# A change to a kernel

A Trainium2 kernel in raw Bass. Each change is traced through the code before it is run; then its result is given, and at the end why.

## The inputs

From the reference program:

~~~python
D_MODEL = 1024
BATCH = 1
SEQ = 256
DEPTH = 2
PLE_DIM = 256
HEAD_DIM = 128
MIX_WIDTH = D_MODEL
N_HEADS_A = MIX_WIDTH // (2 * HEAD_DIM)
A_QK_DIM = HEAD_DIM // 2
A_V_DIM = HEAD_DIM
N_HEADS_B = MIX_WIDTH // (2 * HEAD_DIM)
N_HEADS_C = MIX_WIDTH // HEAD_DIM
ROPE_THETA = 500000.0
ROPE_FRACTION = 4
QBLK = 128
DILATED_PATTERNS = ((128, 1), (512, 4), (2048, 16))
FORGET_BIAS_INIT = 2.0
RMS_EPS = 1e-6
N_EVEN = (DEPTH + 1) // 2
N_ODD = DEPTH // 2
A_QK_WIDTH = N_HEADS_A * 2 * A_QK_DIM
A_V_WIDTH = N_HEADS_A * A_V_DIM
B_WIDTH = N_HEADS_B * HEAD_DIM
EVEN_IN = 2 * A_QK_WIDTH + A_V_WIDTH + 3 * B_WIDTH + N_HEADS_B + MIX_WIDTH
ODD_IN = 4 * MIX_WIDTH
GRID_W = 64
CTX_LEN = 256
HEAD_DIM_2 = 64
A_HEADS = (D_MODEL // HEAD_DIM_2) // 2
A_KV_HEADS = 2
A_WIDTH = A_HEADS * HEAD_DIM_2
B_HEADS = (D_MODEL // HEAD_DIM_2) // 2
B_WIDTH_2 = B_HEADS * HEAD_DIM_2
DECAY_LORA = 64
ICLR_LORA = 64
GATE_LORA = 128
C_HEADS = D_MODEL // HEAD_DIM_2
C_KV_HEADS = 4
def setup_inputs(seed=0):
    out = dict(first_inputs(seed))
    for name, value in second_inputs(seed + 1).items():
        if name != "x":
            out[name + "_2"] = value
    return out
def setup_inputs(seed=0):
    import zlib
    import numpy as np
    out = dict(_drawn_inputs(seed))
    spreads = {}
    factors = {'norm_g': 4.308,
     'b_forget': 64.0,
     'qn_a': 8.0,
     'kn_a': 8.0,
     'qn_b': 8.0,
     'kn_b': 8.0,
     'lam_q1': 8.0,
     'lam_q2': 2.767,
     'subln_g': 8.0,
     'qn_c': 8.0,
     'kn_c': 8.0,
     'b_mod_2': 11.476,
     'q_gain_2': 64.0,
     'k_gain_2': 64.0,
     'rwkv_w2_2': 5.659,
     'rwkv_a0_2': 3.381,
     'rwkv_a2_2': 2.744,
     'rwkv_k_k_2': 64.0,
     'rwkv_k_a_2': 59.576,
     'rwkv_gn_w_2': 64.0,
     'rwkv_gn_b_2': 64.0,
     'sink_2': 177.449,
     'ctx_2': 5.187,
     'c_ctx_2': 5.608,
     'ffn_in_2': 4.73,
     'ffn_out_2': 4.756,
     'rwkv_r_k_2': 8.0,
     'odd_w_in_2': 8.0,
     'odd_w_out_2': 8.0}
    for name, (base, spread) in spreads.items():
        noise = np.random.default_rng([zlib.crc32(name.encode()), seed]).standard_normal(out[name].shape)
        drawn = base * np.exp(spread * noise) if base else spread * noise
        out[name] = __import__('jax').numpy.asarray(drawn.astype(out[name].dtype))
    for name, factor in factors.items():
        out[name] = (out[name] * factor).astype(out[name].dtype)
    return out
~~~

## The kernel

This version passes the check below. Parts that the changes do not touch are left out, as marked.

~~~python
from contextlib import ExitStack
import numpy as np
import concourse.bass as bass
from concourse import mybir
ALU = mybir.AluOpType
ACT = mybir.ActivationFunctionType
F32 = mybir.dt.float32
F32R = mybir.dt.float32r
I32 = mybir.dt.int32
AX_X = mybir.AxisListType.X
P = 128
D = 1024
KC = D // P
SEQ = 256
CTX = 256
TOK = SEQ + CTX
COLS = 256
TILE = KC * COLS
RING = 3
BANKS = 8
SPLITS = 2
LAST_SPLITS = 5
EARLY = 3
# ... lines 24 to 30 stand in the diff
D_FF = 2816
FFC = D_FF // P
C = 64
EPS = 1e-6
GN_EPS = 64e-5
LAM_INIT = 0.8 - 0.6 * float(np.exp(0.0))
MASKED = -1e30
# ... lines 38 to 48 left out
def const_tables():
# ... lines 50 to 90 left out
    win = np.where((np.abs(dist) <= 128) & (k >= 128), 0.0, MASKED)
# ... lines 92 to 101 left out
    for direction in range(2):
        later, earlier = (b, a) if direction == 0 else (a, b)
# ... lines 104 to 137 left out
    at, out = 0, {}
# ... lines 139 to 143 left out
    for layer in range(2):
# ... lines 145 to 173 left out
        self.slot, self.taken = 0, 0
# ... lines 175 to 187 left out
    halves = [("v", tile, m, j) for j, tile in enumerate(mixer["v"]) for m in range(2)]
# ... lines 189 to 201 left out
        for what, later in (("rope", 12), ("stat", 10), ("root", 11), ("square", 9)):
# ... lines 203 to 223 left out
def blend_order(layer):
    if layer == 0:
        main = [("half", 0), ("values", 0)] + [("half", n) for n in range(1, 20)]
        evicted = [0, 2, 3, 4, 5, 9, 10, 11, 12]
        places = (("rope", 3), ("stat", 1), ("root", 2), ("square", 0))
        pairs = [6 + n for n in range(12)] + [18, 19, 20]
    else:
        main = [("values", 0)] + [("half", n) for n in range(10)]
# ... lines 232 to 248 stand in the diff
                if layer and i in OUT_SPLIT_AFTER:
                    yield "out_weight", OUT_SPLIT_AFTER.index(i)
class Step:
    def __init__(self, flat, tok, gain, dim, scale, rope):
        self.flat, self.tok, self.gain, self.dim, self.scale, self.rope = flat, tok, gain, dim, scale, rope
def weight_order():
# ... lines 255 to 265 left out
        for kind, tile, m, _ in mixer_halves(layer):
# ... lines 267 to 282 left out
    quiet = lambda *a, **k: None
    names = "start norm barrier recurrence store".split()
    schedule(dict(blend=blend, project=project, project_parts=project_parts, mixer=mixer, leave=leave, ffn=ffn, **{n: quiet for n in names}))
    return order
# ... lines 287 to 297 stand in the diff
    def __init__(self, kind, tile, m, k0, nk, c):
        self.kind, self.tile, self.m, self.k0, self.nk, self.c = kind, tile, m, k0, nk, c
def ffn_halves(order, n):
    halves = []
    for at, (name, which, j) in enumerate(order):
# ... lines 303 to 310 left out
    halves = []
    for name, j in BLENDS[layer]:
        at = order.index((name, 0, j))
# ... lines 314 to 323 left out
    at = order.index((name, 0, 0))
# ... lines 325 to 333 left out
        self.seen = {}
    def __call__(self, name, more):
        before = self.seen.get(name, 0)
        self.seen[name] = before + more
        return before
def build(nc, ins, out):
    order = weight_order()
    with ExitStack() as ctx:
        def sb(name, shape, dt=F32, stack=ctx):
            return stack.enter_context(nc.sbuf_tensor(name, shape, dt))
        sems = {}
        def sem(name):
            if name not in sems:
                sems[name] = ctx.enter_context(nc.semaphore(name))
            return sems[name]
        psum = [ctx.enter_context(nc.psum_tensor(f"bank{b}", [P, 512], F32)) for b in range(BANKS)]
        bank_full = [sem(f"bank_full{b}") for b in range(BANKS)]
        bank_free = [sem(f"bank_free{b}") for b in range(BANKS)]
        slot_loaded = [sem(f"slot_loaded{r}") for r in range(RING)]
        x = sb("x", [P, KC, TOK])
        with ExitStack() as own:
            hn = sb("hn", [P, KC, TOK], F32, own)
        w_hi = sb("w_hi", [P, SPLITS, KC, P], F32R)
# ... lines 357 to 376 left out
        def const(name):
# ... lines 378 to 383 left out
        def phase(name, shapes, stack=None):
            if stack is not None:
                return {n: sb(f"{name}_{n}", s, dt, stack) for n, (s, dt) in shapes.items()}
            with ExitStack() as own:
                return phase(name, shapes, own)
        f = lambda *s: ([P, *s], F32)
        parts_of_x, parts_of_w = ([P, KC, TOK], F32R), ([P, SPLITS, KC, P], F32R)
# ... lines 391 to 399 left out
        with ExitStack() as stack:
            common = phase("mix", {"const": f(two_n), "small": f(s2_n), "o": f(KC, TOK)}, stack)
            ph3 = phase("rec", {"r": f(4, TOK), "k": f(4, TOK), "v": f(4, TOK), "lora": f(3, TOK), "temps": f(8, TOK),
                                "own": f(4, 2 * TOK), "more": f(8, TOK), "bt1": f(4, TOK),
                                "vt": f(4, 512), "total": f(2, 2, 4, 4)})
            ph2 = phase("mix_in", {"before": f(15, TOK), "x_hi": parts_of_x, "x_lo": parts_of_x, "w_hi": parts_of_w, "w_lo": parts_of_w,
                                   "q": f(4, TOK), "k": f(1, TOK), "v": f(4, P), "pT": f(2, 512)})
            ph2["p"] = hn[:, 0:6, :]
            mixed = [ph2]
# ... lines 409 to 417 stand in the diff
        ph5 = phase("ffn", {n: ([P, k, TOK], F32R) for n, k in (("x_hi", KC), ("x_lo", KC), ("h_hi", FFC), ("h_lo", FFC))})
        chunks_of = phase("ffn_in", {"below": f(2 * KC + FFC, TOK), "scaled": f(KC, TOK)})
        ffn_gate, ffn_hidden = sq2, rs2
        squares = [sq2[:, 0, :], sq2[:, 1, :], rs2[:, 0, :], rs2[:, 1, :]]
        halves_of = [ffn_halves(order, n) for n in range(4)]
        parts_of = [blend_halves(order, layer) for layer in range(2)]
# ... lines 424 to 434 left out
        def mixed_half(layer):
            return lambda n: (mixed[layer]["w_hi"][:, n % SPLITS], mixed[layer]["w_lo"][:, n % SPLITS])
# ... lines 437 to 657 left out
        def recurrence_order():
            sums, products = decays(0)
            rates = [("rates", w, 0, (m,)) for w in ("w2", "a2") for m in range(4)]
            late = [("vt", 2), ("vt", 3), ("bonus", 1), ("vt", 0), ("vt", 1), *rates, ("bonus_in", 0), *sums[0], ("bonus", 0),
# ... lines 662 to 725 left out
        def _(pe):
            turns, tally = Turns(), Tally()
            tile_no = [0]
# ... lines 729 to 734 left out
            def take_bank():
                b, use = turns.next()
                if use:
                    pe.wait_ge(bank_free[b], use)
                return psum[b], bank_full[b]
# ... lines 740 to 750 left out
            def release_tile(product=None):
                done_tiles[0] += 1
                last_product[0] = turns.n - 1 if product is None else product
            def first(mm):
                if done_tiles[0]:
                    mm.then_inc(sem("tile_used"), done_tiles[0])
                    done_tiles[0] = 0
# ... lines 758 to 767 left out
            def second_sums():
                sum_part(KC - 2, 1, KC)
                sum_part(KC - 1, 1, KC + 1)
            def last_banks():
                (lead, lead_full), (later, later_full), (second, second_full) = (take_bank() for _ in range(3))
                to = [[lead[:, 0:SEQ], later[:, 0:SEQ]], [second[:, 0:SEQ], later[:, SEQ:TOK]]]
# ... lines 774 to 789 left out
            def keep_busy(bank, times=WARM):
                for _ in range(times):
                    pe.matmul(bank[:, 0:3 * P], ident, base[:, 0:3 * P], start=True, stop=True)
            def norm(kind, which, tok, summed):
# ... lines 794 to 798 left out
                for kc in range(KC):
                    pe.wait_ge(sem("squares"), n + kc + 1)
                    mm = pe.matmul(bank[:, 0:tok], ones, hn[:, kc, 0:tok], start=kc == 0, stop=kc == KC - 1)
                mm.then_inc(full, 1)
            def wait_normed(kc, later=0):
                pe.wait_ge(sem("normed"), tally.seen.get("normed", 0) - KC * (1 + later) + kc + 1)
# ... lines 805 to 810 stand in the diff
                    pe.wait_ge(sem("w_split"), b_w + c + 1)
                    tile_no[0] = h.tile + 1
                    if h.m == 1:
                        release_tile()
                    bank, full = take_bank()
                    high, low = window_half(c)
# ... lines 817 to 819 left out
                    for kc in range(KC):
                        if c == KC - 1 and kc == KC - 2:
                            sum_squares(KC - 2, [slice(0, tok)])
                        hi, lo = (part[:, kc, :] for part in window_out)
# ... lines 824 to 827 left out
                        if kc == 0 and c > 0:
                            mm.then_inc(sem("w_used"), 1)
# ... lines 830 to 833 left out
            def begin_out(c):
# ... lines 835 to 837 left out
                pe.wait_ge(sem("w_split"), out_base[0] + c + 1)
# ... lines 839 to 842 left out
            def out_part(bank, c, kc, tok):
                high, low = mixed_half(0)(c)
                if c == 0:
                    pe.wait_ge(sem("o_split"), out_base[1] + kc + 1)
                hi, lo = ph2["x_hi"][:, kc, 0:tok], ph2["x_lo"][:, kc, 0:tok]
# ... lines 848 to 851 left out
                if c > 0 and kc == (OUT_FIRST if c < OUT_BEGUN else 0):
                    mm.then_inc(sem("w_used"), 1)
                return pe.matmul(bank[:, 0:tok], low[:, kc, :], hi, start=False, stop=kc == KC - 1)
            out_base = []
            def project_parts(tok):
# ... lines 857 to 870 left out
                def enter(c):
                    h = parts_out[c]
                    pe.wait_ge(sem("w_split"), out_base[0] + c + 1)
# ... lines 874 to 876 left out
                def products(c, t, kc, begins):
                    high, low = mixed_half(0)(c)
                    bank = to[c - KC + 2][t]
                    hi, lo = ph2["x_hi"][:, kc, halves[t]], ph2["x_lo"][:, kc, halves[t]]
# ... lines 881 to 884 left out
                    if kc == 0 and t == c - KC + 2:
                        mm.then_inc(sem("w_used"), 1)
# ... lines 887 to 906 left out
            def rates(w, hf, ms):
                taken = [take_bank() for d in range(2)]
# ... lines 909 to 916 left out
            def blend(layer):
                halves, units = parts_of[layer], blend_units(layer)
                b_w = tally("w_split", len(halves))
                steps = blend_steps(layer)
                norms, scores = head_norms(steps), attention_pairs(units)
                b_r = tally("heads_roped", sum(st.rope is not None for st in steps))
                held = {}
                def feature(what, *how):
                    if what == "rates":
# ... lines 926 to 952 stand in the diff
                    tile_no[0] = h.tile + 1
                    if (h is halves[-1] or halves[n + 1].tile != h.tile):
                        release_tile()
                    bank, full = take_bank()
                    held[h.kind, h.c] = (turns.n - 1) % BANKS, (turns.n - 1) // BANKS
                    high, low = mixed_half(layer)(n)
                    for kc in range(KC):
                        wait_normed(kc)
                        hi, lo = mixed[layer]["x_hi"][:, kc, :], mixed[layer]["x_lo"][:, kc, :]
                        mm = pe.matmul(bank[:, :], high[:, kc, :], hi, start=kc == 0, stop=False)
                        if kc == 0:
                            first(mm)
                        mm = pe.matmul(bank[:, :], high[:, kc, :], lo, start=False, stop=False)
                        if kc == 0 and n > 0:
                            mm.then_inc(sem("w_used"), 1)
                        mm = pe.matmul(bank[:, :], low[:, kc, :], hi, start=False, stop=kc == KC - 1)
                    mm.then_inc(full, 1)
# ... lines 970 to 994 stand in the diff
                        if layer:
                            values()
                    elif what in ("stat", "rope"):
# ... lines 998 to 1065 left out
            def attention_pairs(us):
# ... lines 1067 to 1069 left out
                def step(i):
                    if i < n:
                        two = us[2 * i:2 * i + 2]
                        taken = [take_bank() for _ in two]
# ... lines 1074 to 1109 left out
            def mixer(layer):
# ... lines 1111 to 1113 left out
                taken = {}
# ... lines 1115 to 1159 left out
            def leave(layer):
# ... lines 1161 to 1190 left out
                for c in range(KC):
# ... lines 1192 to 1206 left out
                    if c >= 2:
                        sum_squares(c - 2, token_parts(SEQ, layer))
                for c in (KC - 2, KC - 1):
                    sum_squares(c, token_parts(SEQ, layer))
            def ffn(layer, which, tok):
                halves = halves_of[2 * layer + which]
                b_h, b_w = tally("hidden", FFC), tally("w_split", len(halves))
# ... lines 1214 to 1220 stand in the diff
                taken = [take_bank() for _ in range(2)]
                def enter(n):
                    if n == 2:
                        taken.append(take_bank())
                    pe.wait_ge(sem("w_split"), b_w + n + 1)
                    tile_no[0] = halves[n].tile + 1
                    if n == 1:
                        release_tile()
                def chunk(n, t, cols, kc):
                    begins, ends = t == 0 and kc == 0, cols.stop == tok and kc == KC - 1
                    if begins:
                        enter(n)
                    bank, full = taken[n]
                    hi, lo = ph5["x_hi"][:, kc, cols], ph5["x_lo"][:, kc, cols]
                    w_high, w_low = parts(n, kc)
                    mm = pe.matmul(bank[:, cols], w_high, hi, start=begins, stop=False, skip_group_check=True)
                    if begins:
                        first(mm)
                    mm = pe.matmul(bank[:, cols], w_high, lo, start=False, stop=False, skip_group_check=True)
                    if n and ends:
                        mm.then_inc(sem("w_used"), 1)
                    mm = pe.matmul(bank[:, cols], w_low, hi, start=False, stop=kc == KC - 1, skip_group_check=True)
                    if ends:
                        mm.then_inc(full, 1)
# ... lines 1245 to 1247 left out
                for t, cols in enumerate(parts_of_tokens):
                    late = lags if t == 0 else (0, 0, 0)
# ... lines 1250 to 1259 left out
                for n, h in enumerate(halves):
                    if n < begun or (ends and h.kind == "out" and h.c >= KC - 2):
                        continue
                    pe.wait_ge(sem("w_split"), b_w + n + 1)
# ... lines 1264 to 1279 left out
                    for kc in range(h.nk):
# ... lines 1281 to 1284 left out
                        if h.kind == "out":
                            hi, lo, last = ph5["h_hi"][:, k, 0:tok], ph5["h_lo"][:, k, 0:tok], k == FFC - 1
                            if h.c == 0:
                                pe.wait_ge(sem("hidden"), b_h + k + 1)
                        else:
                            hi, lo, last = ph5["x_hi"][:, kc, 0:tok], ph5["x_lo"][:, kc, 0:tok], kc == KC - 1
# ... lines 1291 to 1294 left out
                        if kc == 0 and n > 0:
                            mm.then_inc(sem("w_used"), 1)
# ... lines 1297 to 1303 left out
                def enter_out(n):
                    pe.wait_ge(sem("w_split"), b_w + n + 1)
# ... lines 1306 to 1308 left out
                def products(n, t, kc, used):
# ... lines 1310 to 1316 left out
                    if used and kc == 0:
                        mm.then_inc(sem("w_used"), 1)
# ... lines 1319 to 1342 left out
            def recurrence():
# ... lines 1344 to 1385 left out
                def step(what, i, *more):
# ... lines 1387 to 1427 left out
                    if what == "products":
# ... lines 1429 to 1444 left out
                        taken = [take_bank() for d in range(2)]
                        for n in range((2, 2, 1)[k]):
                            for g in range(4):
                                for c in range(2):
                                    for d in range(2):
# ... lines 1450 to 1454 left out
                                        if (n, g, c) == ((2, 2, 1)[k] - 1, 3, 1):
                                            mm.then_inc(taken[d][1], 1)
# ... lines 1457 to 1459 left out
                    chunk = [wkv_halves(d)[more[0]] for d in range(2)]
# ... lines 1461 to 1562 left out
        def _(act):
            turns, tally = Turns(), Tally()
# ... lines 1565 to 1574 left out
            def wait_read(free):
                act.wait_ge(free, (turns.n - 1) // BANKS + 1)
            def start():
                act.dma_start(ph1["pos_i"][:], ins["positions"]).then_inc(sem("one_in"), 16)
                act.dma_start(ph1["const"][:], ins["one"]).then_inc(sem("one_in"), 16)
# ... lines 1580 to 1601 left out
            def out_high(kc, tok):
                nc.scalar.activation(ph2["x_hi"][:, kc, 0:tok], ph2["o"][:, kc, 0:tok], ACT.Copy).then_inc(sem("o_hi_ready"), 1)
# ... lines 1604 to 1637 left out
            def rates(w, hf, ms):
                other_table()
                to, bias = (sig, "w0") if w == "w2" else (rate, "a0")
# ... lines 1641 to 1753 left out
            def square_part(c, t, came=None):
# ... lines 1755 to 1760 left out
                if t == 0:
                    act.wait_ge(sem("square_taken"), taken[0] + c - 3)
# ... lines 1763 to 1772 left out
            def square(c, parts, came):
                b, use = came
                if c >= 4:
                    act.wait_ge(sem("square_taken"), taken[0] + c - 3)
                begun, tok = 0, parts[-1].stop
                if c == KC - 1:
                    taken[0] += 4
                    if len(parts) > 1:
# ... lines 1781 to 1783 left out
                        begun = SEQ
                act.wait_ge(bank_free[b], use + 1)
                nc.scalar.activation(squares[c % 4][:, begun:tok], x[:, c, begun:tok], ACT.Square).then_inc(sem("squares"), 1)
            taken = [0]
            def split_high(halves, n, used, place=split_half, private=EARLY, slots=SPLITS):
                h = halves[n]
                act.wait_ge(slot_loaded[h.tile % RING], 16 * (h.tile // RING + 1))
                if n >= slots + private:
                    act.wait_ge(sem("w_used"), used + n - slots + 1)
                nc.scalar.activation(place(n)[0][:, 0:h.nk, :], raw_half(h), ACT.Copy).then_inc(sem("w_hi_ready"), 1)
            def split_high_last(halves, n, used):
                h = halves[n]
                act.wait_ge(slot_loaded[h.tile % RING], 16 * (h.tile // RING + 1))
                if n >= LAST_SPLITS:
                    act.wait_ge(sem("w_used"), used + n - LAST_SPLITS + 1)
                nc.scalar.activation(last_half(n)[0][:, 0:h.nk // 2], raw_last(h), ACT.Copy).then_inc(sem("w_hi_ready"), 1)
            def norm_stage(kind, which, tok, summed):
                exp_and_ln()
                if not summed:
                    for kc in range(KC):
                        act.wait_ge(sem(f"x_in{kc // 2}"), 16)
                        nc.scalar.activation(hn[:, kc, 0:tok], x[:, kc, 0:tok], ACT.Square).then_inc(sem("squares"), 1)
# ... lines 1806 to 1808 left out
                begun = EARLY
                if kind == "split" and tok == TOK:
                    begun = early_splits(which)
                    if begun == 0:
                        split_high(halves_of[0], 0, 0)
                        begun = 1
                for t, cols in enumerate(by_token):
                    if t == 0 or not deferred(which):
                        root_of_sums(t, cols)
                if which == (1, 6):
                    for n in range(EARLY):
# ... lines 1820 to 1826 stand in the diff
                    b = tally("x_scaled", KC * len(by_token))
                    x_hi = (ph5 if kind == "split" else mixed[layer])["x_hi"]
                    for n in range(KC * len(by_token)):
                        kc, part = n % KC, by_token[n // KC]
                        act.wait_ge(sem("x_scaled"), b + n + 1)
# ... lines 1832 to 1837 left out
                        nc.scalar.activation(x_hi[:, kc, part], scaled[:, kc, part], ACT.Copy).then_inc(sem("x_hi_ready"), 1)
                        if deferred(which) and n == SECOND_AT - 1:
                            second_squares()
                        if deferred(which) and n == SECOND_AT + 1:
# ... lines 1842 to 1847 stand in the diff
                        turns.next()
                    if not steps[i].gain:
                        return
                    if what == "square":
# ... lines 1852 to 1893 left out
            def attention_pairs(us):
# ... lines 1895 to 1897 left out
                def step(i):
                    taken = [turns.next() for _ in range(2)] if i < n else []
# ... lines 1900 to 1922 left out
            def mixer(layer):
                halves, units = mixer_halves(layer), mixer_units(layer)
                evicted, raw = {}, []
# ... lines 1926 to 1931 left out
                def dense(h):
# ... lines 1933 to 1935 left out
                    if kind == "v":
                        nc.scalar.activation(ph1["v"][:, m, c * COLS:(c + 1) * COLS], bank[:, 0:COLS], ACT.Copy).then_inc(free, 1)
# ... lines 1938 to 1978 left out
            def leave(layer):
                b_u, b_x = tally("gate_used", KC), tally("x_embedded", KC)
                for c in range(KC):
                    bank, free = full_bank()
                    nc.scalar.activation(hn[:, c, 0:SEQ], bank[:, 0:SEQ], ACT.Copy).then_inc(free, 1)
# ... lines 1984 to 1986 left out
                def embedded(c):
                    act.wait_ge(sem("x_embedded"), b_x + c + 1)
                    if c >= 4:
                        act.wait_ge(sem("square_taken"), taken[0] + c - 3)
# ... lines 1991 to 2009 left out
            def ffn(layer, which, tok):
                halves = halves_of[2 * layer + which]
                b_g, b_p, b_u = tally("gate_ready", FFC), tally("product_ready", FFC), tally("w_used", len(halves) - 1)
                other_table()
                act.wait_ge(sem("normed"), tally.seen["normed"])
                def updated(h):
# ... lines 2016 to 2022 stand in the diff
                            split_high_last(halves, k, b_u)
                    elif n == 0:
                        split_high(halves, EARLY, b_u)
                        split_high(halves, EARLY + 1, b_u)
                    elif EARLY + 1 < n + 1 < len(halves):
                        split_high(halves, n + 1, b_u)
# ... lines 2029 to 2038 left out
                    else:
                        if h.k0 == 0 and h.m == 0:
# ... lines 2041 to 2044 left out
                            if h.c == KC - 2 and ends:
                                last_came[KC - 2], last_came["later"], last_came[KC - 1] = turns.next(), turns.next(), turns.next()
                            else:
                                pair_of[h.c // 2] = [turns.next(), turns.next()]
# ... lines 2049 to 2056 stand in the diff
                    first_squares()
                else:
                    updated(h)
            def fetch_two():
                act.dma_start(ph2["const"][:], ins["two"]).then_inc(sem("two_in"), 16)
                act.dma_start(ph2["small"][:], ins["small_two"]).then_inc(sem("two_in"), 16)
            def fetch_window():
                act.dma_start(ph4["const"][:], ins["win"]).then_inc(sem("window_in"), 16)
            def recurrence():
# ... lines 2066 to 2089 left out
                def step(d, what, i, *more):
# ... lines 2091 to 2099 left out
                    elif what == "products" and more[0] == 0:
                        if i:
                            act.wait_ge(sem(f"mt_ready{d}"), LEVELS * i)
                        half = more[1] ^ d
# ... lines 2104 to 2165 left out
            def store():
                act.wait_ge(sem("normed"), tally.seen.get("normed", 0))
                act.dma_start(out, hn[:, :, 0:SEQ]).then_inc(sem("stored"), 16)
# ... lines 2169 to 2177 left out
        def _(dve):
            turns, tally, side = Turns(), Tally(), Modulation()
# ... lines 2180 to 2189 left out
            def wait_read(free):
                dve.wait_ge(free, (turns.n - 1) // BANKS + 1)
# ... lines 2192 to 2255 left out
            def split_low(halves, n, place=split_half):
                h = halves[n]
                if n == 0:
                    split_base[0] = tally("w_hi_ready", len(halves))
                dve.wait_ge(sem("w_hi_ready"), split_base[0] + n + 1)
                high, low = place(n)
                V.tensor_tensor(low[:, 0:h.nk, :], raw_half(h), high[:, 0:h.nk, :].bitcast(F32),
                                ALU.subtract).then_inc(sem("w_split"), 1)
            def split_low_last(halves, n):
# ... lines 2265 to 2268 left out
                high, low = last_half(n)
                V.tensor_tensor(low[:, 0:h.nk // 2], raw_last(h), high[:, 0:h.nk // 2].bitcast(F32),
                                ALU.subtract).then_inc(sem("w_split"), 1)
            def norm(kind, which, tok, summed=None):
# ... lines 2273 to 2290 left out
                to = ph5 if kind == "split" else mixed[which[0]]
                def low_part(n):
                    kc, cols = chunks[n]
                    dve.wait_ge(sem("x_hi_ready"), b_hi + n + 1)
                    V.tensor_tensor(to["x_lo"][:, kc, cols], scaled[:, kc, cols], to["x_hi"][:, kc, cols].bitcast(F32),
                                    ALU.subtract).then_inc(sem("normed"), 1)
                for n, (kc, cols) in enumerate(chunks):
                    if n == SECOND_AT and deferred(which):
                        gated_part(KC - 2, 1)
                        gated_part(KC - 1, 1)
# ... lines 2301 to 2309 stand in the diff
                    if n == 0 and len(by_token) > 1 and not deferred(which):
# ... lines 2311 to 2316 stand in the diff
            kept = [0]
            def shift(c):
                bank, free = full_bank()
                b3 = bank[:, :].rearrange("p (s t) -> p s t", s=2)
# ... lines 2321 to 2339 left out
                V.tensor_tensor(ph2["x_lo"][:, kc, 0:tok], ph2["o"][:, kc, 0:tok], ph2["x_hi"][:, kc, 0:tok].bitcast(F32),
                                ALU.subtract).then_inc(sem("o_split"), 1)
# ... lines 2342 to 2395 left out
            def bonus_in(hf):
                cols = half_cols[hf]
                for m in range(4):
                    last = V.scalar_tensor_tensor(bonus_of[hf][:, m, :], ph3["r"][:, m, cols], param("r_k", m), ph3["k"][:, m, cols],
# ... lines 2400 to 2460 left out
            def gated_add(bank, free, layer, v, c, parts):
                for k in range(parts[-1].stop // SEQ):
                    cols = slice(k * SEQ, (k + 1) * SEQ)
                    last = V.scalar_tensor_tensor(x[:, c, cols], bank[:, cols], modv[:, layer, v, c, k:k + 1],
# ... lines 2465 to 2575 left out
            def mixer(layer):
# ... lines 2577 to 2579 left out
                evicted, beside = {}, [None]
# ... lines 2581 to 2591 left out
                def rope_tables():
                    magic = 1.5 * 2 ** 23
                    two_pi = 2 * np.pi
                    hi = float(np.float32(6.28125))
                    mid = float(np.float32(np.round((two_pi - hi) * 2 ** 20) / 2 ** 20))
                    lo = float(two_pi - hi - mid)
# ... lines 2598 to 2648 left out
            def leave(layer):
# ... lines 2650 to 2656 left out
                held = [turns.next() for c in range(KC)]
# ... lines 2658 to 2661 left out
                for c in range(KC):
# ... lines 2663 to 2666 left out
                    V.tensor_tensor(hn[:, c, 0:SEQ], hn[:, c, 0:SEQ], ph1["gate"][:, c % 2, :], ALU.mult).then_inc(sem("gate_used"), 1)
                    dve.wait_ge(sem("gate_used"), b_u + c + 1)
                    V.tensor_tensor(hn[:, c, 0:SEQ], hn[:, c, 0:SEQ], x[:, c, 0:SEQ], ALU.add).then_inc(sem("x_embedded"), 1)
                    products(c)
                dve.wait_ge(sem("x_embedded"), b_x + KC)
                for c in range(0, KC, 4):
# ... lines 2673 to 2679 stand in the diff
                    dve.wait_ge(sem("hidden_hi"), b_h + c + 1)
                    V.tensor_tensor(ph5["h_lo"][:, c, 0:tok], ffn_hidden[:, c % 2, 0:tok],
                                    ph5["h_hi"][:, c, 0:tok].bitcast(F32), ALU.subtract).then_inc(sem("hidden"), 1)
                for n, h in enumerate(halves):
# ... lines 2684 to 2707 left out
                    else:
                        if h.k0 == 0 and h.m == 0:
                            if h.c == 4:
                                take_sums(next_parts)
                            if h.c == KC - 2 and ends:
                                last_came[KC - 2], last_came["later"], last_came[KC - 1] = turns.next(), turns.next(), turns.next()
                            else:
# ... lines 2715 to 2720 stand in the diff
                    last_gate["at"] = layer, 2 if which == 0 else 8
                    if (layer, which) == (0, 1):
                        split_low(halves_of[2], 0)
                    first_updates([2] if (layer, which) == (0, 1) else [])
            def recurrence():
# ... lines 2726 to 2758 left out
                begun = set()
# ... lines 2760 to 2767 left out
                def step(d, what, i, *more):
# ... lines 2769 to 2773 left out
                    elif what == "products":
                        k, nth = more
                        half = nth ^ d
# ... lines 2777 to 2791 left out
                        else:
                            parts = (((way["kkt"], LEVELS + 1), (way["rkt"], LEVELS + 2)), ((way["rbt"], LEVELS + 2),))[k - 1]
                            for n, (dst, mask) in enumerate(parts):
                                last = V.tensor_tensor(four(dst[i % 2][:, cols]), four(bank[:, 256 * n:256 * n + 256]),
# ... lines 2796 to 2948 left out
~~~

## The check

Each version is built for the chip and then run in the instruction-level simulator with its race detector on. The run must end, and the outputs must be finite and agree with the reference within bounds. A version can fail by a data race, a semaphore race, a deadlock, NaN or inf, wrong values, a read of memory that it has not written, or a refusal by the build. The simulator fills memory that was never written with NaN and refuses most reads of bytes that still belong to an earlier tile. The race detector takes semaphore waits and drains, with what follows from them, as order. Queue order serves between TensorE's matmuls and transposes, except in the row-tile case below; on another engine it does not order a compute instruction's write after an earlier compute instruction's read, whatever the distance. It also counts as data races, when nothing orders them, two engines on one PSUM bank and 32-partition quadrant, reads included; two matmuls from different row tiles of one tiling mode into one bank and quadrant; and two Pool instructions in which different Q7 cores both read or both write the same 16 partitions, the cores being counted from each operand's start partition. A wait on an engine's compute instruction covers its earlier compute instructions. Most reads of SBUF or PSUM bytes last written under another tensor's name are refused, padding included.

## Change 1, to the kernel above

~~~diff
--- before.py
+++ after.py
@@ -24,7 +24,7 @@
 OUT_FIRST = 4
 OUT_BEGUN = 2
 WARM, WARM_PARTED = 9, 5
-LAGS_LATE = 0, 2, 4
+LAGS_LATE, JOIN_LATE = (0, 2, 4), 5
 LAGS_ENTRY, SUM_AT, SECOND_AT = (0, 0, 4), 4, 2
 PAIR_LAG = 2
 AHEAD = 3
@@ -232,17 +232,21 @@
         evicted = [1 + n for n in range(10)]
         places = (("rope", 1),)
         pairs = [5 + n // 2 for n in range(12)] + [len(main)] * 7
+    later_events = []
     for at, item in enumerate(main + [("none", 0)]):
-        if item[0] == "half" and item[1] + 1 < (20, 10)[layer]:
+        if item[0] == "half" and (1, 0)[layer] <= item[1] < (19, 9)[layer]:
             yield "next", item[1] + 1
         if layer == 0:
             for event in FEATURES_BEFORE.get(at, ()):
                 yield "feature", event
         yield item
-        for what, later in places:
-            for i, begun in enumerate(evicted):
-                if begun + later == at:
-                    yield what, i
+        later_events += [(what, i) for what, later in places for i, begun in enumerate(evicted) if begun + later == at]
+        if layer == 0 and at < 2:
+            yield from [event for event in later_events if event[0] == "square"]
+            later_events = [event for event in later_events if event[0] != "square"]
+            continue
+        yield from later_events
+        later_events = []
         for i, place in enumerate(pairs):
             if place == at:
                 yield "pair", i
@@ -287,11 +291,11 @@
 def token_parts(tok, parted):
     return [slice(0, SEQ), slice(SEQ, TOK)] if parted else [slice(0, tok)]
 def parted_norm(kind, tok):
-    return kind == "split" and tok == TOK
+    return kind in ("split", "mixed") and tok == TOK
 def ends_by_tokens(layer, which):
-    return (layer, which) == (0, 1)
+    return (layer, which) in ((0, 1), (1, 0))
 def deferred(which):
-    return which in ((0, 6), (1, 0))
+    return which in ((0, 6), (1, 0), (1, 3))
 def early_splits(which):
     return 0 if which == (0, 0) else EARLY
 class Half:
@@ -409,9 +413,8 @@
             for ph in (ph2, ph3):
                 ph.update(common)
         win_at, win_n = columns({n: CONST_WIDTH[n] for n in CONST_GROUPS["win"]})
-        ph4 = phase("win", {"const": f(win_n), "q": f(10, TOK), "v": f(4, 256), "o": f(KC, TOK),
+        ph4 = phase("win", {"const": f(win_n), "x_hi": parts_of_x, "x_lo": parts_of_x, "q": f(10, TOK), "v": f(4, 256), "o": f(KC, TOK),
                             "p": f(6, 400), "pT": f(2, 384),
-                            "x_hi": parts_of_x, "x_lo": parts_of_x,
                             "w_hi": ([P, OUT_SLOTS, KC, P], F32R), "w_lo": ([P, OUT_SLOTS, KC, P], F32R)})
         mixed.append(ph4)
         window_out = [ph4["o"][:, :, cols].bitcast(F32R) for cols in (slice(0, SEQ), slice(SEQ, TOK))]
@@ -805,6 +808,8 @@
             def norm_and_count(kind, which, tok, summed=None):
                 norm(kind, which, tok, kind != "gain" if summed is None else summed)
                 tally("normed", KC * len(token_parts(tok, parted_norm(kind, tok))))
+                if kind in ("split", "mixed"):
+                    tally("x_hi_ready", KC * len(token_parts(tok, parted_norm(kind, tok))))
             def project(name, layer, tok):
                 b_w = tally("w_split", KC)
                 for c, h in enumerate(window_halves):
@@ -926,27 +931,44 @@
                         rates(*how)
                 def k_and_values():
                     (bank, full), (v_bank, v_full) = take_bank(), take_bank()
-                    keep_busy(bank)
+                    keep_busy(bank, WARM_PARTED)
                     pe.wait_ge(sem("w_split"), b_w + 1)
                     tile_no[0] = halves[0].tile + 1
                     w = ring[halves[0].tile % RING]
-                    high, low = mixed_half(layer)(0)
                     held["v"] = (turns.n - 1) % BANKS, (turns.n - 1) // BANKS
-                    for kc in range(KC):
-                        wait_normed(kc)
-                        hi, lo = mixed[layer]["x_hi"][:, kc, :], mixed[layer]["x_lo"][:, kc, :]
-                        mm = pe.matmul(bank[:, :], high[:, kc, :], hi, start=kc == 0, stop=False)
-                        if kc == 0:
+                    q_bank, q_full = take_bank()
+                    held[halves[1].kind, halves[1].c] = (turns.n - 1) % BANKS, (turns.n - 1) // BANKS
+                    def chunk(n, to, half, cols, kc):
+                        high, low = mixed_half(layer)(n)
+                        begins = kc == 0 and half == 0
+                        hi, lo = mixed[layer]["x_hi"][:, kc, cols], mixed[layer]["x_lo"][:, kc, cols]
+                        mm = pe.matmul(to[:, cols], high[:, kc, :], hi, start=begins, stop=False, skip_group_check=True)
+                        if begins:
                             first(mm)
-                        pe.matmul(bank[:, :], high[:, kc, :], lo, start=False, stop=False)
-                        mm = pe.matmul(bank[:, :], low[:, kc, :], hi, start=False, stop=kc == KC - 1)
-                        if kc == KC - 1:
-                            mm.then_inc(full, 1)
-                        for t in range(4):
-                            mm = pe.matmul(v_bank[:, t * P:(t + 1) * P], hn[:, kc, t * P:(t + 1) * P], w[:, kc * COLS + P:(kc + 1) * COLS],
-                                           start=kc == 0 and t == 0, stop=kc == KC - 1, skip_group_check=True)
-                    mm.then_inc(v_full, 1)
-                    release_tile()
+                        mm = pe.matmul(to[:, cols], high[:, kc, :], lo, start=False, stop=False, skip_group_check=True)
+                        if n and half and kc == 0:
+                            mm.then_inc(sem("w_used"), 1)
+                        return pe.matmul(to[:, cols], low[:, kc, :], hi, start=False, stop=kc == KC - 1, skip_group_check=True)
+                    for half, cols in enumerate(token_parts(TOK, True)):
+                        late = KC if half else JOIN_LATE
+                        for at in range(KC + late):
+                            if at < KC:
+                                wait_normed(at, 1 - half)
+                                mm = chunk(0, bank, half, cols, at)
+                                if half and at == KC - 1:
+                                    mm.then_inc(full, 1)
+                                for t in (2 * half, 2 * half + 1):
+                                    mm = pe.matmul(v_bank[:, t * P:(t + 1) * P], hn[:, at, t * P:(t + 1) * P], w[:, at * COLS + P:(at + 1) * COLS],
+                                                   start=at == 0 and t == 0, stop=at == KC - 1, skip_group_check=True)
+                                if half and at == KC - 1:
+                                    mm.then_inc(v_full, 1)
+                                    release_tile()
+                            if at >= late:
+                                if half == 0 and at == late:
+                                    pe.wait_ge(sem("w_split"), b_w + 2)
+                                    tile_no[0] = halves[1].tile + 1
+                                mm = chunk(1, q_bank, half, cols, at - late)
+                    mm.then_inc(q_full, 1)
                 def dense(n):
                     h = halves[n]
                     pe.wait_ge(sem("w_split"), b_w + n + 1)
@@ -970,25 +992,28 @@
                 def values():
                     w = take_tile()
                     taken = [take_bank() for _ in range(2)]
-                    keep_busy(taken[0][0])
                     held["v"] = (turns.n - 1) % BANKS, (turns.n - 1) // BANKS
-                    for kc in range(KC):
-                        wait_normed(kc)
-                        for t in range(4):
-                            bank, full = taken[t // 2]
-                            mm = pe.matmul(bank[:, t % 2 * COLS:(t % 2 + 1) * COLS], hn[:, kc, t * P:(t + 1) * P],
-                                           w[:, kc * COLS:(kc + 1) * COLS], start=kc == 0 and t % 2 == 0, stop=kc == KC - 1,
-                                           skip_group_check=True)
-                            if t == 0 and kc == 0:
-                                first(mm)
-                            if t % 2 and kc == KC - 1:
-                                mm.then_inc(full, 1)
+                    for half, (bank, full) in enumerate(taken):
+                        for kc in range(KC):
+                            if (half, kc) == (0, SECOND_AT):
+                                second_sums()
+                            pe.wait_ge(sem("x_hi_ready"), tally.seen["x_hi_ready"] - KC * (2 - half) + kc + 1)
+                            for m in range(2):
+                                t = 2 * half + m
+                                mm = pe.matmul(bank[:, m * COLS:(m + 1) * COLS], hn[:, kc, t * P:(t + 1) * P],
+                                               w[:, kc * COLS:(kc + 1) * COLS], start=kc == 0 and m == 0, stop=kc == KC - 1,
+                                               skip_group_check=True)
+                                if t == 0 and kc == 0:
+                                    first(mm)
+                        mm.then_inc(full, 1)
                     release_tile()
                 for what, i in blend_order(layer):
                     if what == "feature":
                         feature(*i)
                     elif (what, i, layer) == ("half", 0, 0):
                         k_and_values()
+                    elif (what, i, layer) == ("half", 1, 0):
+                        continue
                     elif what == "half":
                         dense(i)
                     elif what == "values":
@@ -1214,7 +1239,7 @@
                 last_ffn = layer == 1 and which == 1
                 def parts(n, kc):
                     return (t[:, kc // 2, kc % 2, :] if last_ffn else t[:, kc, :] for t in (last_half(n) if last_ffn else split_half(n)))
-                next_parts = token_parts(tok, (layer, which) == (0, 1))
+                next_parts = token_parts(tok, (layer, which) != (1, 1))
                 begun = 2 if last_ffn else EARLY
                 entry = deferred((layer, 6 * which))
                 lags = LAGS_ENTRY if entry else (0, 0, 0) if last_ffn else LAGS_LATE
@@ -1820,7 +1845,6 @@
                         split_high_last(halves_of[3], n, 0)
                 if kind == "mixed":
                     (fetch_window if which[0] else fetch_two)()
-                    split_high(parts_of[which[0]], 0, 0, mixed_half(which[0]), 0)
                 if kind in ("split", "mixed"):
                     layer, v = which
                     scaled = scaled_of(which)
@@ -1842,6 +1866,8 @@
                             root_of_sums(1, by_token[1])
                         if begun < EARLY and n in (0, 2):
                             split_high(halves_of[0], 1 + n // 2, 0)
+                        if kind == "mixed" and n == 2:
+                            split_high(parts_of[layer], 1 - layer, 0, mixed_half(layer), 0)
             def head_norms(steps, ready=None):
                 def step(what, i):
                     if what == "rope" and steps[i].rope:
@@ -2016,7 +2042,7 @@
                     square(h.c, next_parts, pair_of[h.c // 2][h.m])
                 pair_of = {}
                 ends = ends_by_tokens(layer, which)
-                next_parts = token_parts(tok, (layer, which) == (0, 1))
+                next_parts = token_parts(tok, (layer, which) != (1, 1))
                 for n, h in enumerate(halves):
                     if layer == 1 and which == 1:
                         for k in range(EARLY if n == 0 else n + AHEAD, min(n + AHEAD + 1, len(halves))):
@@ -2049,8 +2075,11 @@
                     before = halves[n - 1]
                     if n and before.kind == "out" and before.k0 + before.nk == FFC and not (ends and before.c >= KC - 2):
                         updated(before)
-                if len(next_parts) > 1:
+                if (layer, which) in ((0, 0), (0, 1)):
                     act.wait_ge(sem("w_used"), b_u + len(halves) - 2)
+                if (layer, which) == (0, 0):
+                    split_high(parts_of[0], 0, 0, mixed_half(0), 0)
+                if (layer, which) == (0, 1):
                     for n in range(EARLY):
                         split_high(halves_of[2 * layer + which + 1], n, 0)
                 if ends:
@@ -2301,9 +2330,7 @@
                     if n == SECOND_AT + 3 and deferred(which):
                         mean_of_sums(1, by_token[1])
                     V.tensor_tensor(scaled[:, kc, cols], x[:, kc, cols], rstd[:, cols], ALU.mult).then_inc(sem("x_scaled"), 1)
-                    if n == 0 and kind == "mixed":
-                        split_low(parts_of[which[0]], 0, mixed_half(which[0]))
-                    elif which == (1, 6) and n in (0, 2, 4):
+                    if which == (1, 6) and n in (0, 2, 4):
                         split_low_last(halves_of[3], n // 2)
                     elif which == (0, 0) and n in (0, 2, 4):
                         split_low(halves_of[0], n // 2)
@@ -2311,6 +2338,8 @@
                         mean_of_sums(1, by_token[1])
                     if n:
                         low_part(n - 1)
+                    if kind == "mixed" and n == 3:
+                        split_low(parts_of[which[0]], 1 - which[0], mixed_half(which[0]))
                     if 5 <= n < 8 and len(by_token) > 1:
                         refine_step(n - 5, rstd[:, by_token[1]], ms2[:, 0, by_token[1]])
                 low_part(len(chunks) - 1)
@@ -2673,7 +2702,7 @@
                     link(V.tensor_copy(x[:, c:c + 4, 0:SEQ], hn[:, c:c + 4, 0:SEQ]))
             def ffn(layer, which, tok):
                 halves = halves_of[2 * layer + which]
-                next_parts = token_parts(tok, (layer, which) == (0, 1))
+                next_parts = token_parts(tok, (layer, which) != (1, 1))
                 ends = ends_by_tokens(layer, which)
                 b_g, b_p, b_h = tally("gate_ready", FFC), tally("product_ready", FFC), tally("hidden_hi", FFC)
                 def hidden_low(c):
@@ -2715,6 +2744,8 @@
                                 pair = [turns.next(), turns.next()]
                         if h.k0 + h.nk == FFC and not (ends and h.c >= KC - 2):
                             b, use = pair[h.m]
+                            if h.c == KC - 1 and (layer, which) == (0, 0):
+                                split_low(parts_of[0], 0, mixed_half(0))
                             dve.wait_ge(bank_full[b], use + 1)
                             gated_add(psum[b], bank_free[b], layer, 2 if which == 0 else 8, h.c, next_parts)
                 if ends:
~~~

### Trace

1. The hunks in order.
   - `JOIN_LATE` is 5.
   - `blend_order` yields no "next" at half 0 of layer 0 and holds non-square events at places 0 and 1 of layer 0.
   - `parted_norm` takes in "mixed"; `ends_by_tokens` takes in (1,0); `deferred` takes in (1,3).
   - `ph4` moves `x_hi`, `x_lo` up behind `const`.
   - PE now tallies `x_hi_ready`. `k_and_values` works by token halves and joins half 1 on a third bank. `values` goes by halves, waits on `x_hi_ready` and calls `second_sums()`.
   - `next_parts` is parted for all but (1,1).
   - ACT and DVE split the first blend half of layer 0 at the end of ffn (0,0), half 1 inside norm (0,3), and half 0 of layer 1 inside norm (1,3).

2. Counts. A mixed norm covers 512 tokens in two parts, so `normed` and `x_hi_ready` rise by 16. `wait_normed(at, 1 - half)` asks seen - 16 + at + 1 in the first half and seen - 8 + at + 1 in the second: at=0 gives 1 and 9 of 16, at=7 gives 8 and 16. `dense` uses later=0, so kc=0 asks 9, which covers all first-part chunks. `values` asks seen - 16 + kc + 1, then seen - 8 + kc + 1. These agree with the order of `chunks`.

3. Does `values` read `hn` safely without `normed`? DVE writes `scaled` and increments `x_scaled`; ACT waits on `x_scaled` before its Copy, which increments `x_hi_ready`. The read of hn follows through ACT, and it does not need `x_lo`.

4. PSUM in `k_and_values`. `begins = kc == 0 and half == 0` starts each of the k and q banks once. As the Trainium skill's PSUM page states, first_mm clears written-bits for the whole bank on the written quadrants, so columns 256–511 find clear bits and are overwritten at their first product, then accumulate. The v bank starts once at t=0, at=0; t=1, 2, 3 likewise first overwrite. `keep_busy` leaves bits on `bank`, and the start at kc=0 clears them. In `values` each bank starts at kc=0, m=0. Sums are right.

5. Bank order. PE takes k, v, q. The readers meet half 0, values, half 1 in main order, hence k, v, q too. Head 0's stat event falls at place 1 and could take a bank between v and q; the `continue` keeps it in `later_events` until after place 2. The square event takes none on the printed lines and stays early. At place 2 the events become stat 0, root 0, square 1, a valid chain. The contents of `FEATURES_BEFORE` are left out, so a bank-taking feature at places 1 or 2 cannot be checked.

6. Weight slots in blend 0. Halves 0 and 1 occupy slots 0 and 1. Half 2's split waits for used + 2 - 2 + 1 = used + 1. That increment is in chunk 1 at `n and half and kc == 0`; there late is KC, so at=8, after all of chunk 0's products. Slot 0 is free by then. Chunk 1's products need only `w_split` b_w + 2, supplied inside norm (0,3). No cycle. "next" yields 2 to 19 for layer 0 and 1 to 9 for layer 1, none repeated.

7. Splitting half 0 at the end of ffn (0,0). `split_low` with n=0 sets `split_base`. It sits at h.c = KC - 1 with the final k part, the last half, when the ffn's own splits are done; later `split_low` with n=1 uses that base. Does DVE waiting for the high part before gating c=7 lock ACT? ACT's last loop trip squares c=6, which DVE has gated earlier; ACT then waits for b_u + len - 2, splits, and only then squares c=7. It ends.

8. Does that split land on bytes still read? `ph2` w_hi starts at two_n and s2_n bytes plus 16 + 30 + 16 + 16 = 78 KiB from the phase base; `ph5` h_lo spans 76 to 120 KiB. Count len - 2 shows that half len - 2 has begun, so products of halves up to len - 3 are done. If tiles carry eight chunks, the remaining two halves read chunks 16 to 21, in 64–76 and 108–120 KiB. w_hi slot 0 takes 4 KiB from 78 KiB plus constants, and w_lo from 86 KiB plus constants. They are clear while constants stay under 18 KiB. The widths are left out; the large `rec` phase beside ring, x and split buffers makes more than that unlikely.

9. Norm (1,3) deferred, on three engines.
   - ACT at n=1 does `second_squares`, at n=2 the weight split, at n=3 `root_of_sums(1)`.
   - DVE at n=2 does both `gated_part`, at n=3 `split_low` after low_part(2), at n=5 `mean_of_sums(1)`.
   - ACT's n=3 Copy precedes its root, so low_part(3) in DVE trip 4 is met and DVE reaches n=5.
   - PE calls `second_sums()` at kc=2, after x_hi_ready for kc 0 and 1; ACT's squares follow n=1. No cycle.

10. What do these early writes hit while last ffn (1,0) products may run? `x_hi` and `x_lo` now lie from const to const + 32 KiB, on ph5's dead `x_hi`/`x_lo` and only the lowest `h_hi` chunks. In the old place they would have met the upper h_hi chunks. `w_hi` keeps its offset, about 84.6 KiB plus const, over h_lo; ACT writes it after `second_squares`, which needs the gated parts and so the finished products. `w_lo` follows `gated_part` on DVE. The window constants' DMA comes after the first root, when the in-products are over.

11. hn is released before `w_hi` is allocated, so hn shares bytes with the global w_hi and probably w_lo. DVE writes hn chunks 0 and 1, first 256 columns, before `gated_part`: bytes 0–1023 and 2048–3071, both in w_hi slot 0. Can second-token products still read slot 0? If the last held half sits in slot 1, or the first sums come after those reads on PE, the writes are ordered by the sums. The interleaving of products and sums and `split_half` are left out. From n=2 on, the gate orders everything. This remains open, not shown to fail.

12. Other places. For ffn (0,0), parted squares and sums use existing branches for `len(parts) > 1`, and DVE and PE use the same `next_parts`. Norm (0,3) follows the non-deferred two-part path of (0,0). No buffer grows.

13. The riskiest new access is the early hn write of norm (1,3) over the split buffers; the printed closing line is `if n == SECOND_AT and deferred(which)`, which covers all but chunks 0 and 1, and those touch slot 0 only. Next is the feature order in step 5. Printed counts, banks and waits close, so a pass is forecast, with a data race the main alternative.

Verdict before the run: it passes the check (chance of passing: 66 in 100).

### Result

The version failed with a data race.

~~~text
RaceCondition: Single-core race (core 0)
WRITE(hn) without proper synchronization with prior op READ(w_hi) which is PE instruction #11003, but this WRITE is only synchronized with PE instructions through #11001.
Prior Instruction I-14331 :  PE Matmult out=[dt.float32@bank6_set:[[512, 128], [1, 256]]] in=[dt.float32r@ffn_h_lo_set+10496:[[11264, 128], [1, 256]], dt.float32r@w_hi_set+512:[[2048, 128], [1, 128]]] start_tensor_calc=False stop_tensor_calc=False tile_size=(128, 128) tile_position=(0, 0) 
Current Instruction I-25474 : DVE TensorTensor out=[dt.float32@hn_set+512:[[4096, 128], [1, 256]]] in=[dt.float32@x_set+512:[[4096, 128], [1, 256]], dt.float32@rstd2_set:[[1024, 128], [1, 256]]] op=AluOpType.mult  update:S[x_scaled]++1
~~~

## Trying a fix

Step 11 found it: `hn`+512 is chunk 1, written at n=1 before `gated_part`. `w_hi`+512 is slot 0, kc=4, read for `h_lo` chunk 20, second tokens, as PE #11003. The sums cover only #11001. The repair must gate before that write; only norm (1,3) is affected.

~~~diff
--- before.py
+++ after.py
@@ -2325,5 +2325,5 @@
                                     ALU.subtract).then_inc(sem("normed"), 1)
                 for n, (kc, cols) in enumerate(chunks):
-                    if n == SECOND_AT and deferred(which):
+                    if n == (SECOND_AT - 1 if kind == "mixed" else SECOND_AT) and deferred(which):
                         gated_part(KC - 2, 1)
                         gated_part(KC - 1, 1)
~~~

In norm (1,3) both `gated_part` calls now precede the write of chunk 1, so the wait for the finished `later` bank covers the reads of kc 4 and 5. Chunk 0 touches only kc 0 and 1, which come before #11001. No count changes. ACT still meets `second_squares` after its n=1 Copy, so no cycle is seen. The left-out body of `gated_part` and faults later in layer 1 are the remaining risks. Chance of passing: 82 in 100.

The patched version passed the check.

The run confirms that gating before trip 1 removes the race and exposes no second fault in the simulator; the patched version was not run on a chip. The patch cures the fault, giving up only the overlap of chunk 1's `hn` write, and whatever follows it, with the pending products. "The sums cover only #11001" and the wait inside `gated_part` rest on left-out lines. "only norm (1,3) is affected" likewise depends on the left-out `scaled_of`.

## Why change 1 failed

The check gives the rule: a write needs a semaphore order after another engine's earlier read of the same bytes. Before the change, ffn (1,0) did not end by tokens and norm (1,3) was not deferred, so the last banks were gated whole before the norm wrote.

A chip is exposed too: the Trainium skill's overview calls unsynchronised access by independent engines a real hazard, and a late matmul would multiply by norm values. Actual corruption there was not run.

The trace in hindsight. Step 11 reached the place but left it with "This remains open, not shown to fail". Step 13 took "those touch slot 0 only" as a close, though slot 0 is precisely what is read.

The escape "If the last held half sits in slot 1" was left as a condition and not tested. Step 8 had two remaining halves reading chunks 16 to 21. `SPLITS` is 2, so if the halves alternate slots one of the two is in slot 0, and `last_banks` gives both second-token columns in `later`. `split_half` is left out, but the message shows slot 0 read for chunk 20. The other escape, first sums after those reads, is denied by the message for chunk 1. For chunk 0, which covers kc 0 and 1, it likely holds: the patched version still writes that chunk before the gate, and passes.

The older deferred norms are of kind "split". For norm (1,0), the printed `"scaled": f(KC, TOK)` in `ffn_in` is likely the target, which would keep it off `w_hi`; `scaled_of` is left out.

Step 10's 84.6 KiB should be 16 + 16 + 20 + 4 + 16 + 9.375 + 3 = 84.375. Step 5's open feature order is unchanged in the patched version, which passed.

To carry over. When a deferral is extended to a stage that writes a different buffer, list what shares that buffer's bytes, and check that every write made before the deferred wait is ordered after the pending products that read those bytes.
